# A change to a kernel

A Trainium2 kernel in raw Bass. Each change is traced through the code before it is run; then its result is given, and at the end why.

## The inputs

From the reference program:

~~~python
D_MODEL = 2048
BATCH = 1
SEQ = 256
DEPTH = 1
DEC_BATCH = 8
DEC_SEQ = 16
PAST_LEN = 128
CHUNK = 64
N_META = 16
D_CONV = D_MODEL // 2
CONV_W = 3
D_SSM = D_MODEL // 2
SSM_H = 16
SSM_G = D_SSM // SSM_H
SSM_P = 64
N_EGROUPS = 4
EXPERTS_PER_GROUP = 8
N_EXPERTS = N_EGROUPS * EXPERTS_PER_GROUP
TOP_K_IN_GROUP = 2
D_EXPERT = D_MODEL // 8
EPS = 1e-6
D_IN = 3 * D_CONV + D_SSM + 2 * D_MODEL
DT_MIN = 1e-3
DT_MAX = 1e-1
kernel_name = "gated_conv_s5_hmoe_stream_step"
_drawn_inputs = setup_inputs
def setup_inputs(seed: int = 0) -> dict:
    key = jax.random.key(seed)
    ks = jax.random.split(key, 32)
    f32 = jnp.float32
    nrm = lambda k, shape, scale: jax.random.normal(k, shape, f32) * scale
    n_idx = jnp.arange(SSM_P, dtype=f32)
    log_dt = jax.random.uniform(ks[9], (DEPTH, SSM_G), f32, math.log(DT_MIN), math.log(DT_MAX))
    return {
        "x_prompt": nrm(ks[0], (BATCH, SEQ, D_MODEL), 1.0),
        "x_sample": nrm(ks[1], (DEC_BATCH, DEC_SEQ, D_MODEL), 1.0),
        "state_conv": nrm(ks[2], (DEPTH, DEC_BATCH, CONV_W - 1, D_CONV), 1.0),
        "state_ssm_re": nrm(ks[3], (DEPTH, DEC_BATCH, SSM_G, SSM_P), 0.1),
        "state_ssm_im": nrm(ks[4], (DEPTH, DEC_BATCH, SSM_G, SSM_P), 0.1),
        "meta_tokens": nrm(ks[5], (N_META, D_MODEL), 1.0),
        "norm1": 1.0 + nrm(ks[6], (DEPTH, D_MODEL), 0.02),
        "w_in": nrm(ks[7], (DEPTH, D_MODEL, D_IN), D_MODEL ** -0.5),
        "conv_w": nrm(ks[8], (DEPTH, CONV_W, D_CONV), CONV_W ** -0.5),
        "lam_re": -0.5 + nrm(ks[10], (DEPTH, SSM_G, SSM_P), 0.01),
        "lam_im": math.pi * n_idx + nrm(ks[11], (DEPTH, SSM_G, SSM_P), 0.01),
        "log_dt": log_dt,
        "ssm_b_re": nrm(ks[12], (DEPTH, SSM_G, SSM_P, SSM_H), (2 * SSM_H) ** -0.5),
        "ssm_b_im": nrm(ks[13], (DEPTH, SSM_G, SSM_P, SSM_H), (2 * SSM_H) ** -0.5),
        "ssm_c_re": nrm(ks[14], (DEPTH, SSM_G, SSM_H, SSM_P), (2 * SSM_P) ** -0.5),
        "ssm_c_im": nrm(ks[15], (DEPTH, SSM_G, SSM_H, SSM_P), (2 * SSM_P) ** -0.5),
        "ssm_d": nrm(ks[16], (DEPTH, D_SSM), 1.0),
        "w_glu": nrm(ks[17], (DEPTH, D_SSM, D_SSM), D_SSM ** -0.5),
        "w_conv_out": nrm(ks[18], (DEPTH, D_CONV, D_MODEL), D_CONV ** -0.5),
        "w_ssm_out": nrm(ks[19], (DEPTH, D_SSM, D_MODEL), D_SSM ** -0.5),
        "w_o": nrm(ks[20], (DEPTH, D_MODEL, D_MODEL), D_MODEL ** -0.5),
        "norm2": 1.0 + nrm(ks[21], (DEPTH, D_MODEL), 0.02),
        "w_coarse": nrm(ks[22], (DEPTH, D_MODEL, N_EGROUPS), D_MODEL ** -0.5),
        "w_fine": nrm(ks[23], (DEPTH, D_MODEL, N_EXPERTS), D_MODEL ** -0.5),
        "w_gate": nrm(ks[24], (DEPTH, N_EXPERTS, D_MODEL, D_EXPERT), D_MODEL ** -0.5),
        "w_up": nrm(ks[25], (DEPTH, N_EXPERTS, D_MODEL, D_EXPERT), D_MODEL ** -0.5),
        "w_down": nrm(ks[26], (DEPTH, N_EXPERTS, D_EXPERT, D_MODEL), D_EXPERT ** -0.5),
        "final_norm": 1.0 + nrm(ks[27], (D_MODEL,), 0.02),
    }
def setup_inputs(seed=0):
    import zlib
    import numpy as np
    out = dict(_drawn_inputs(seed))
    spreads = {}
    factors = {}
    for name, (base, spread) in spreads.items():
        noise = np.random.default_rng([zlib.crc32(name.encode()), seed]).standard_normal(out[name].shape)
        drawn = base * np.exp(spread * noise) if base else spread * noise
        out[name] = __import__('jax').numpy.asarray(drawn.astype(out[name].dtype))
    for name, factor in factors.items():
        out[name] = (out[name] * factor).astype(out[name].dtype)
    return out
~~~

## The kernel

This version passes the check below. Parts that the changes do not touch are left out, as marked.

~~~python
from contextlib import ExitStack
import concourse.bass as bass
from concourse import mybir
F32 = mybir.dt.float32
F32R = mybir.dt.float32r
U32 = mybir.dt.uint32
I32 = mybir.dt.int32
ALU = mybir.AluOpType
ACT = mybir.ActivationFunctionType
AX = mybir.AxisListType
P = 128
L = 16
UW = 256
UK = 8
RAW, SPL = 2, 2
MRAW = 6
# ... lines 17 to 23 left out
def build(nc, ins, outs):
# ... lines 25 to 28 left out
    D = w_in.shape[1]
    DH = w_glu.shape[1]
    NB = x_sample.shape[0]
    NPC = (x_prompt.shape[1] + meta.shape[0]) // L
    NCH = NPC + NB
    T = NCH * L
    KD, KH = D // P, DH // P
    NG, NP_, NH = b_re.shape[1], b_re.shape[2], b_re.shape[3]
    NST = NG * NP_ // P
    SPF = NST // KH
    NE = w_gate.shape[1]
    NEG = w_coarse.shape[2]
# ... lines 41 to 43 left out
    Q = 4
    TQ = T // Q
# ... lines 46 to 52 left out
    with ctx:
        def sb(name, shape, dt=F32):
            return ctx.enter_context(nc.sbuf_tensor(name, shape, dt))
        def sem(name):
            return ctx.enter_context(nc.semaphore(name))
        def dram(name, shape, dt=F32):
            return nc.dram_tensor(name, shape, dt, kind="Internal").ap()
        vbuf = dram("vbuf", (T, D))
# ... lines 61 to 81 left out
        stat = sb("stat", [P, 8, Q])
        base = (nc.sbuf_base + 31) // 32 * 32
        end = nc.sbuf_usable_end
        def at(name, off, shape, dt=F32):
            n = 4
            for s in shape[1:]:
                n *= s
            assert base + off + n <= end, (name, base + off + n, end)
            return nc.alloc_sbuf_tensor_at(name, shape, dt, offset=base + off)
        UNIT = UK * UW
        UB = UNIT * 4
        TB = T * 4
        a_raw, a_spl = 0, RAW * UB
        a_u = a_spl + SPL * 2 * UB
        a_m = a_u + 2 * KD * TB
        a_t = a_m + KD * TB
        a_xs = a_t + 2 * KH * TB
        a_st = a_xs + KH * TB
        a_bc = a_st + 2 * KH * TB
# ... lines 101 to 104 left out
        uHL = at("uHL", a_u, [P, 2, KD, T], F32R)
        mrg = at("mrg", a_m, [P, KD, T])
        zp = at("zp", a_m, [P, KH, L + 2, NCH])
        zl = at("zl", a_m + (KH * (L + 2) * NCH * 4 + 63) // 64 * 64, [P, KH, 2, 1 + NB])
        tHL = at("tHL", a_t, [P, 2, KH, T], F32R)
        xs = at("xs", a_xs, [P, KH, T])
        st = at("st", a_st, [P, 2, L, 2, SPF, NCH])
        gHL = at("gHL", a_st, [P, 2, KH, T], F32R)
        BT = at("BT", a_bc, [P, KH, 2, P])
        CT = at("CT", a_bc + KH * 2 * P * 4, [P, KH, 2, SPF, NH])
        AP_ = at("AP_", a_m + (KD - 2) * TB, [P, 2 * LVL, 2, NST])
# ... lines 116 to 122 stand in the diff
        ldrow = at("ldrow", a_p + 512, [P, 2])
        ldx = at("ldx", a_p + 1024, [P, P])
        crow = at("crow", a_p + 1536, [P, 2, KH, P])
# ... lines 126 to 135 left out
        ctc = at("ctc", a_tmp + 2 * TB + 2048, [P, 2, 2, SPF * 32])
        usc = at("usc", a_tmp + 2 * TB + 4096, [P, 2, T])
        a_gt = a_tmp + 4 * TB + 4096
        cvrow = at("cvrow", a_m + 9 * TB + TB // 2, [P, DH])
# ... lines 140 to 161 stand in the diff
        sg = at("sg", a_r, [P, DE])
        act_ = at("act_", a_r + 1024, [P, DE])
        aTH = at("aTH", a_r + 2048, [P, 2, C], F32R)
        aTL = at("aTL", a_r + 2048 + 1024, [P, 2, C], F32R)
        slots = at("slots", a_k, [P, NE, 2], U32)
        idg = at("idg", a_k + 512, [P, 2], U32)
        ids = at("ids", a_k + 544, [P, 2], U32)
        wk = at("wk", a_k + 1024, [P, 2, Q])
# ... lines 170 to 176 stand in the diff
        i8 = rt("i8", 1536, [P, Q, 8], U32)
        lmask = rt("lmask", 1792, [P, Q, EPG, NEG])
        lfg = rt("lfg", 2816, [P, Q, EPG])
# ... lines 180 to 188 left out
        cex = rt("cex", 8704, [P, Q, NEG])
        lst = rt("lst", 9216, [P, P])
        one = rt("one", 9728, [P, P])
# ... lines 192 to 198 stand in the diff
        oaT = at("oaT", a_m + KD * C * 4, [P, 2, C])
        oslots = at("oslots", a_m + KD * C * 4 + 2 * C * 4 + 64, [P, NITEM, 2], U32)
        yk = at("yk", 0, [P, 2, 2, D])
        fnb = at("fnb", 4 * D * 4, [P, D])
        fsq = at("fsq", 5 * D * 4, [P, 2, D])
        PS = ctx.enter_context(nc.psum_tensor("PS", [P, 8, 512], F32))
        B_BU, B_Y, B_TR = 4, 6, 7
        raw_in = [sem(f"raw_in{s}") for s in range(RAW)]
        hi_done, lo_done, unit_used = sem("hi_done"), sem("lo_done"), sem("unit_used")
        grp_done = sem("grp_done")
        dve_read = sem("dve_read")
        sig_done = sem("sig_done")
# ... lines 211 to 225 left out
        ptr_read = sem("ptr_read")
# ... lines 227 to 238 left out
        y_done, y_read = sem("y_done"), sem("y_read")
# ... lines 240 to 242 left out
        gel_done = sem("gel_done")
        yh_done, yl_done = sem("yh_done"), sem("yl_done")
        gp_done, gh_done, gl_done = sem("gp_done"), sem("gh_done"), sem("gl_done")
        mh_done, ml_done = sem("mh_done"), sem("ml_done")
# ... lines 247 to 250 left out
        hT_done, htr, htk_done = sem("hT_done"), sem("htr"), sem("htk_done")
        hrow = [sem("hrow0"), sem("hrow1")]
        res_done, xst_done, wr_done, mg_done = sem("res_done"), sem("xst_done"), sem("wr_done"), sem("mg_done")
        ldx_done, bb_done, ctz, zl_done, f_sq = (sem("ldx_done"), sem("bb_done"), sem("ctz"), sem("zl_done"),
                                                 sem("f_sq"))
        pst = sem("pst")
        xgz = sem("xgz")
# ... lines 258 to 264 stand in the diff
        es_done, pos_done = sem("es_done"), sem("pos_done")
        rt_done = sem("rt_done")
        sc_out = [sem(f"sc_out{n}") for n in range(8)]
        sl_in = sem("sl_in")
        m_in = [sem(f"m_in{s}") for s in range(MRAW)]
        mhi, mlo = sem("mhi"), sem("mlo")
# ... lines 271 to 285 left out
        def ge(eng, s, v):
            if not (isinstance(v, int) and v <= 0):
                eng.wait_ge(s, v)
        class Own:
            def __init__(self, eng, s, start=0):
                self.eng, self.s, self.n, self.base = eng, s, 0, start
            def __call__(self, ins):
                ins.then_inc(self.s, 1)
                self.n += 1
                self.eng.wait_ge(self.s, self.base + self.n)
            def loop(self, start):
                self.base, self.n = start, 0
# ... lines 298 to 301 left out
        n_gl = n_ga + 3 * KD // 2
# ... lines 303 to 306 left out
        g_ga = g_xb + KH // 2
# ... lines 308 to 310 left out
        NH2, ND2 = KH // 2, KD // 2
# ... lines 312 to 337 left out
        def _(sp):
# ... lines 339 to 341 left out
            def load(n, view, k0, col):
# ... lines 343 to 345 left out
                sp.dma_start(raw[:, s, :].rearrange("p (k c) -> p k c", k=UK),
                             view[:, k0:k0 + UK, bass.ds(col * UW, UW)]).then_inc(raw_in[s], 16)
            for g in range(NH2):
                if g == 1:
                    for c, src in enumerate((b_re, b_im)):
                        sp.dma_start(bnat[:, c], src[0].rearrange("(s g) p h -> (g p) s h", g=2)).then_inc(b_in, 16)
                    for c, src in enumerate((c_re, c_im)):
                        for d in range(2):
                            sp.dma_start(crow[:, c, :, d * NP_:(d + 1) * NP_],
                                          src[0].rearrange("(m g) h p -> (g h) m p", g=P // NH)).then_inc(c_in, 16)
# ... lines 356 to 380 left out
            sp.wait_ge(gl_done, NH2)
# ... lines 382 to 385 left out
            cursor = [0]
            def mload(n, src, k):
                s = cursor[0] % MRAW
# ... lines 389 to 403 stand in the diff
            def load_d(n, e):
                for h in range(2):
                    mload(n + h, w_down_v[e][:, :, h * (D // 2):(h + 1) * (D // 2)], 2)
            sp.wait_ge(ml_done, 4)
# ... lines 408 to 421 left out
            sp.wait_ge(rt_done, 1)
# ... lines 423 to 434 left out
            sp.dma_start(fnb[:, :], bcast(final_norm, D)).then_inc(fn_in, 16)
            yv = ybuf.rearrange("(t k) d -> t k d", k=2)
            def store(q):
                sp.wait_ge(f_out, q + 1)
                for j in range(q * JQ, (q + 1) * JQ):
                    for p0, n, dst in rows_of(j, y_prompt[0], y_sample, None):
                        sp.dma_start(dst, htok[p0:p0 + n, q, :]).then_inc(f_st, 16)
            for q in range(Q):
                ge(sp, f_add, q - 1)
                sp.dma_start(yk[0:TQ, q % 2], yv[q * TQ:(q + 1) * TQ]).then_inc(yk_in[q % 2], 16)
# ... lines 445 to 450 left out
        def _(act):
# ... lines 452 to 473 left out
            def bu_prepare(ft, par):
# ... lines 475 to 478 left out
                for half in range(2):
                    p0, c0 = 64 * half, NH * half
# ... lines 481 to 495 left out
            for q in range(Q):
# ... lines 497 to 499 left out
                act.activation(sq[0:TQ, :], xt[0:TQ, q, :], ACT.Square,
                               accum_out=stat[0:TQ, 0, q:q + 1]).then_inc(ss_done, 1)
# ... lines 502 to 505 left out
            for k in range(KD):
                if k == 0:
                    act.wait_ge(ptr_read, 1)
                act.wait_ge(xtr, k + 1)
                act.activation(uHL[:, 0, k, :], PS[:, k % 4, 0:T], ACT.Copy,
                               scale=vecs[:, k:k + 1]).then_inc(uh_done, 1)
# ... lines 512 to 521 left out
            act.wait_ge(dve_read, NH2)
# ... lines 523 to 531 left out
            for g in range(NH2):
                hi(n_xb + 2 * g + 2)
                if g == 1:
                    act.wait_ge(ptr_read, 13)
# ... lines 536 to 540 left out
                act.activation(tHL[:, 0, 2 * g:2 * g + 2, :], tmp[:, :, :], ACT.Copy).then_inc(th_done, 1)
                hi(n_xb + 2 * g + 3)
            act.nop().then_inc(sig_done, 1)
            for g in range(ND2):
                n = n_ga + 3 * g
                hi(n + 2)
                act.wait_ge(unit_used, n + 2)
                ge(act, dve_read, g + g_ga)
# ... lines 549 to 578 stand in the diff
                    act.wait_ge(unit_used, n + 2)
# ... lines 580 to 598 stand in the diff
                if not tail:
                    hi(n + 3)
            w_o_group(0, 0, False)
            w_o_group(0, 1, False)
            with act.Fori(1, ND2 // 2 - 1) as i:
                w_o_group(i, 0, False)
                w_o_group(i, 1, False)
# ... lines 606 to 627 stand in the diff
                cursor[0] += 1
                assert n0 % MRAW == r
# ... lines 630 to 636 stand in the diff
                    act.activation(xTH[:, 4 * b:4 * b + 4, :].rearrange("p k c -> p (k c)"),
                                   PS[:, 2 + b % 2, 0:4 * C], ACT.Copy).then_inc(xh_done, 1)
            def ah(e):
                act.wait_ge(a_tr, e + 1)
                ge(act, dn_done, e)
                act.activation(aTH[:, :, :].rearrange("p k c -> p (k c)"), PS[:, 1, 0:2 * C],
                               ACT.Copy).then_inc(ah_done, 1)
            def y_out(e):
                act.wait_ge(dn_done, e + 1)
                ge(act, yo_out, e * 16)
                act.activation(yo[0:C, :].rearrange("p (n c) -> p n c", n=4), PS[0:C, 4:8, :],
                               ACT.Copy).then_inc(yo_done, 1)
# ... lines 649 to 652 left out
            act.wait_ge(htr, ND2)
            for s in range(4):
                mhi_(s, 0, s)
            xh(0)
# ... lines 657 to 662 stand in the diff
                    y_out(e - 2)
                n0 = 4
                if not last:
# ... lines 666 to 684 left out
            with act.If(over > 0):
                act.nop().then_inc(o_ye, 1)
                with act.Fori(0, (MORE - 1) * NE) as n:
                    act.wait_ge(o_tr, n + 1)
                    act.activation(oxT[:, :, :].rearrange("p (b k) c -> p b (k c)", b=4), PS[:, 2:6, 0:4 * C],
                                   ACT.Copy).then_inc(o_tc, 1)
# ... lines 691 to 693 left out
                    act.activation(oaT[:, :, :].rearrange("p k c -> p (k c)"), PS[:, 1, 0:2 * C],
                                   ACT.Copy).then_inc(o_ac, 1)
                    act.wait_ge(o_dn, n + 1)
                    act.activation(yo[0:C, :].rearrange("p (n c) -> p n c", n=4), PS[0:C, 4:8, :],
                                   ACT.Copy).then_inc(o_ye, 1)
            act.nop()
            for q in range(Q):
# ... lines 701 to 703 left out
                act.activation(fsq[0:TQ, q % 2, :], htok[0:TQ, q, :], ACT.Square,
                               accum_out=stat[0:TQ, 4, q:q + 1]).then_inc(f_ss, 1)
# ... lines 706 to 708 left out
        def _(pe):
            PT = (spH, spL)
            batch = [0]
# ... lines 712 to 753 left out
            def group(n, b, rhs, units=2):
                for u in range(units):
                    products(n + u, b, rhs, u * UK, u == 0, u == units - 1)
# ... lines 757 to 792 left out
            pe.wait_ge(ptr_read, batch[0])
# ... lines 794 to 796 left out
            for i in range(NH2):
                for c in range(2):
                    pe.wait_ge(dve_read, 2 * i + g_cv + c - 1)
# ... lines 800 to 811 left out
            for g in range(ND2):
                n = n_ga + 3 * g
                pe.wait_ge(dve_read, g + g_ga - 1)
# ... lines 815 to 817 left out
                pe.wait_ge(dve_read, g + g_ga)
                ge(pe, tl_done, NH2)
                group(n + 2, 2, tHL, 1)
            pe.wait_ge(y_read, KH)
# ... lines 822 to 826 left out
            for g in range(NH2):
                if g == 0:
                    pe.wait_ge(yl_done, 2)
                    pe.wait_ge(sig_done, ND2 + 1)
                elif g == 1:
# ... lines 832 to 847 stand in the diff
                    ge(pe, htk_done, 2 * g + m - 1)
                    for q in range(Q):
                        ins = pe.transpose(PS[0:TQ, 4 + m, q * P:(q + 1) * P], hT[:, h, m, q * TQ:(q + 1) * TQ],
# ... lines 851 to 858 left out
            def w_o_group(i, h, first):
                g, n = 2 * i + h, n_wo + 4 * i + 2 * h
                if isinstance(g, int) and g == 0:
                    pe.wait_ge(sig_done, 2 * ND2 + NH2 + 1)
                    pe.wait_ge(ml_done, 2)
                elif isinstance(g, int) and g == 1:
                    pe.wait_ge(dve_read, g_ga + 2 * ND2)
# ... lines 866 to 868 left out
                if isinstance(g, int) and g == 0:
                    pe.wait_ge(ml_done, 4)
# ... lines 871 to 874 left out
                pe.wait_ge(xst_done, g + 1)
# ... lines 876 to 879 left out
                ins.then_inc(res_done, 1)
            w_o_group(0, 0, True)
            w_o_group(0, 1, False)
            with pe.Fori(1, ND2 // 2) as i:
# ... lines 884 to 890 stand in the diff
                    pe.matmul(PS[0:TQ, 7, q * NE:(q + 1) * NE], lst[0:TQ, 0:TQ] if r == q else one[0:TQ, 0:TQ],
                              esum[0:TQ, r, :], start=r == 0, stop=r == q)
# ... lines 893 to 906 left out
            def gate_up(e, n0):
                pe.wait_ge(xl_done, e * 4 + 4)
                ge(pe, am_done, e)
                for half in range(2):
                    pe.wait_ge(mlo, n0 + 2 * half + 2)
# ... lines 912 to 917 left out
                    ins.then_inc(gu_full if half else gu_half, 1)
# ... lines 919 to 924 left out
            def down(e, n0):
                pe.wait_ge(al_done, e + 1)
                ge(pe, yo_done, e)
                pe.wait_ge(mlo, n0 + 2)
# ... lines 929 to 979 left out
        def _(dve):
# ... lines 981 to 991 left out
            TT, TS = dve.tensor_tensor, dve.tensor_scalar
            def correct(ft, x):
                par = ft % 2
                cc = Own(dve, d_cc, ft * 4 * (L - 1) + 16 * x)
                shape = [P, 2, SPF, NPC - 1]
# ... lines 997 to 1121 left out
            for c in range(2):
                for b in range(2):
                    dve.wait_ge(ptr, k + 1)
                    for half in range(2):
                        p = slice(64 * half, 64 * half + 64)
                        src = PS[p, 6 + k % 2, :].rearrange("p (f s g h) -> p f s g h", f=4, s=SPF, g=2)[:, :, :, half, :]
# ... lines 1128 to 1166 left out
            dve.wait_ge(dve_read, g_xb)
# ... lines 1168 to 1172 left out
            dve.tensor_copy(zp[:, :, 0:2, NPC:NCH].rearrange("p t k b -> p t b k"),
                            PS[:, 6 + k % 2, 0:2 * NB * KH].rearrange("p (t b k) -> p t b k", t=KH, k=2)).then_inc(d_in, 1)
            dve.wait_ge(d_in, own.n)
            dve.nop().then_inc(ptr_read, 1)
            k += 1
            for g in range(NH2):
# ... lines 1179 to 1190 left out
                dve.wait_ge(unit_used, n + 2)
# ... lines 1192 to 1194 left out
                dve.nop().then_inc(dve_read, 1)
                if g == 0:
                    for b in range(2):
                        dve.wait_ge(ptr, k + 1)
                        dve.tensor_copy(cvrow[0:2 * (1 + NB), 512 * b:512 * (b + 1)],
                                        PS[0:2 * (1 + NB), 6 + k % 2, :]).then_inc(ptr_read, 1)
# ... lines 1201 to 1203 left out
                TT(tHL[:, 1, 2 * g:2 * g + 2, :], tmp[:, :, :], tHL[:, 0, 2 * g:2 * g + 2, :].bitcast(F32),
                   ALU.subtract).then_inc(tl_done, 1)
            dve.wait_ge(out_in, 16 * 4)
            for g in range(ND2):
# ... lines 1208 to 1221 stand in the diff
                    rows = NST if x % 3 == 0 else P
                    ins = dve.tensor_copy(frow[0:rows, x, :], PS[0:rows, 6 + k % 2, P * (x - x0):P * (x - x0 + 1)])
                ins.then_inc(ptr_read, 1)
                k += 1
            for g in range(NH2):
                lo(n_gl + g + 2)
# ... lines 1228 to 1255 stand in the diff
                    dve.tensor_copy(htok[0:TQ, :, bass.ds((2 * g + m2) * P, P)],
                                    PS[0:TQ, 4 + m2, :].rearrange("p (q c) -> p q c", q=Q)).then_inc(htk_done, 1)
            def w_o_group(i, h, first, last):
# ... lines 1259 to 1267 left out
            with dve.Fori(1, ND2 // 2 - 1) as i:
                w_o_group(i, 0, False, False)
                w_o_group(i, 1, False, False)
# ... lines 1271 to 1284 stand in the diff
            TT(cex[t], lg[t, :, 0:NEG], bc(r(0), NEG), ALU.subtract).then_inc(r_arg, 1)
            R(dve.memset(cpad[t], -3.0e38))
            R(dve.tensor_copy(cpad[t, :, 0:NEG], lg[t, :, 0:NEG]))
            for q in range(Q):
                R(dve.max(m8[t, q], cpad[t, q]))
# ... lines 1290 to 1296 stand in the diff
                 oh4[t].unsqueeze(2).to_broadcast([TQ, Q, EPG, NEG]), ALU.mult))
            R(dve.tensor_reduce(lfg[t], lmask[t], AX.X, ALU.add))
            for q in range(Q):
                R(dve.max(v8[t, q], lfg[t, q]))
            TT(r(2), v8[t, :, 1], v8[t, :, 0], ALU.subtract).then_inc(r_arg, 1)
# ... lines 1302 to 1304 left out
            R(dve.tensor_copy(r(5), j8[t, :, 1]))
            for kk in range(2):
                R(dve.scalar_tensor_tensor(out=r(10 + kk), in0=r(1), scalar=float(EPG), in1=r(4 + kk),
# ... lines 1308 to 1320 stand in the diff
                R(TT(ep[t, kk], pos, ek[t, kk], ALU.mult))
                R(dve.tensor_reduce(r(12 + kk), ep[t, kk], AX.X, ALU.add))
            R(dve.tensor_reduce(rs[t, 18, 0:1], PS[t, 7, Q * NE:(Q + 1) * NE], AX.X, ALU.max))
# ... lines 1324 to 1332 left out
            R(dve.scalar_tensor_tensor(out=trow[t].rearrange("p q k -> p k q"), in0=r(12, 14), scalar=float(NITEM),
                                       in1=r(10, 12), op0=ALU.mult, op1=ALU.add))
            for kk in range(2):
# ... lines 1336 to 1354 stand in the diff
                    TT(xTL[:, 4 * b:4 * b + 4, :].rearrange("p k c -> p (k c)"), PS[:, 2 + b % 2, 0:4 * C],
                       xTH[:, 4 * b:4 * b + 4, :].rearrange("p k c -> p (k c)").bitcast(F32),
                       ALU.subtract).then_inc(xl_done, 1)
            def al(e):
                dve.wait_ge(ah_done, e + 1)
                TT(aTL[:, :, :].rearrange("p k c -> p (k c)"), PS[:, 1, 0:2 * C],
                   aTH[:, :, :].rearrange("p k c -> p (k c)").bitcast(F32), ALU.subtract).then_inc(al_done, 1)
# ... lines 1362 to 1411 left out
        def _(pool):
# ... lines 1413 to 1415 left out
            pool.affine_select(out=ident[:, :], in_=ident[:, :], compare_op=ALU.not_equal, fill=1.0, base=0,
                               pattern=[[-1, P]], channel_multiplier=1).then_inc(idn, 1)
# ... lines 1418 to 1429 left out
            with pool.Fori(0, KH // 2) as i:
                for par in range(2):
                    ft = 2 * i + par
                    f = bass.ds(ft * SPF, SPF)
                    for dst, src in zip(coef, (A1, A2)):
                        pool.tensor_copy(dst[:, :, :], src[:, :, f]).then_inc(cf_done, 1)
# ... lines 1436 to 1441 left out
                    for j in range(L):
                        c0 = NPC if j == 0 else 0
# ... lines 1444 to 1448 left out
                    for lv in range(LVL):
                        n = NPC - (1 << lv)
                        t1, t2 = [x[:, 0:2 * SPF * n].rearrange("p (c s h) -> p c s h", c=2, s=SPF) for x in (tA, tB)]
# ... lines 1452 to 1468 stand in the diff
                for kk in range(2):
                    pool.indirect_dma_start(
# ... lines 1471 to 1482 stand in the diff
                                        in_offset=bass.IndirectOffsetOnAxis(ap=idg[0:C, 0:1], axis=0),
                                        bounds_check=T - 1, oob_is_err=False).then_inc(s, 16)
            def scatter(s):
# ... lines 1486 to 1543 left out
~~~

## The check

Each version is built for the chip and then run in the instruction-level simulator with its race detector on. The run must end, and the outputs must be finite and agree with the reference within bounds. A version can fail by a data race, a semaphore race, a deadlock, NaN or inf, wrong values, a read of memory that it has not written, or a refusal by the build. The simulator fills memory that was never written with NaN and refuses most reads of bytes that still belong to an earlier tile.

## Change 1, to the kernel above

~~~diff
--- before.py
+++ after.py
@@ -116,7 +116,6 @@
         assert 2 * LVL * 2 * NST * 4 <= 2 * TB
         xt = at("xt", a_m, [P, Q, D])
         sq = at("sq", a_st, [P, D])
-        mjunk = at("mjunk", 4 * UB, [P, D])
         farc = at("farc", a_st + D * 4, [P, NITEM * 2], U32)
         a_p = (a_m + Q * D * 4 + 63) // 64 * 64
         vrow = at("vrow", a_p, [P, P])
@@ -140,22 +139,26 @@
         assert KH * (L + 2) * NCH * 4 + 640 <= 9 * TB + TB // 2 and 9 * TB + TB // 2 + DH * 4 <= (KD - 2) * TB
         gt = at("gt", a_gt, [P, T])
         frow = at("frow", a_gt, [P, 6, P])
-        xt2 = at("xt2", a_t, [P, Q, D])
-        assert a_t + Q * D * 4 <= a_st + 2 * KH * TB
-        a_h = (a_t + Q * D * 4 + 31) // 32 * 32
-        htok = at("htok", a_h, [P, Q, D])
+        a_h = a_t + Q * D * 4
+        htok = at("htok", a_t, [P, Q, D])
+        xt2 = at("xt2", a_h, [P, Q, D])
+        assert a_h >= a_xs and a_h + Q * D * 4 <= a_bc + 2 * KH * P * 4
         a_w = a_h + Q * D * 4
         hT = at("hT", a_w, [P, 2, 2, T])
         g2b = at("g2b", a_w + 4 * TB, [P, D])
         a_k = a_w + 4 * TB + D * 4
-        mraw = at("mraw", 6 * 2 * UB, [P, MRAW, UNIT])
+        SQ1 = D * 3 // 4
+        mjunk = at("mjunk", a_m, [P, SQ1])
+        mraw_a = at("mraw_a", 6 * 2 * UB, [P, MRAW // 2, UNIT])
+        mraw_b = at("mraw_b", a_h, [P, MRAW // 2, UNIT])
+        mraw = [t[:, x, :] for t in (mraw_a, mraw_b) for x in range(MRAW // 2)]
         M_ORDER = (1, 2, 0, 3, 4, 5)
-        assert 13 * UB >= a_m and 15 * UB <= a_t and 16 * UB <= a_t + 5120 and 18 * UB <= a_t + 24576
+        assert 13 * UB >= a_m and 15 * UB <= a_t
         mH = at("mH", 0, [P, 6, UNIT], F32R)
         mL = at("mL", 6 * UB, [P, 6, UNIT], F32R)
         xTH = at("xTH", a_k + 1152, [P, KD, C], F32R)
         xTL = at("xTL", a_k + 1152 + KD * C * 4, [P, KD, C], F32R)
-        xg = at("xg", a_t + 24576, [P, D])
+        xg = at("xg", a_h + 24576, [P, D])
         assert 24576 + D * 4 <= Q * D * 4
         yo = at("yo", a_w + 4 * TB, [P, D])
         a_r = a_w
@@ -170,7 +173,7 @@
         flag = at("flag", a_k + 1024 + 64, [P, 1], I32)
         wr = at("wr", a_k + 1152, [P, KD, NR])
         xst = at("xst", a_k + 1152 + KD * NR * 4, [P, Q, UW])
-        rt = lambda name, off, shape, dt=F32: at(name, a_t + off, shape, dt)
+        rt = lambda name, off, shape, dt=F32: at(name, a_spl + SPL * UB + off, shape, dt)
         lg = rt("lg", 0, [P, Q, NR])
         cpad = rt("cpad", 1024, [P, Q, 8])
         m8 = rt("m8", 1280, [P, Q, 8])
@@ -192,7 +195,6 @@
         iota_e = rt("iota_e", 10240, [P, NE])
         toki = rt("toki", 10368, [P, Q])
         cnt = rt("cnt", 10496, [P, NE])
-        vst = at("vst", a_t + 13312, [P, 2, D // 2])
         ogu = at("ogu", 0, [P, 2, KD, DE])
         odn = at("odn", 2 * KD * DE * 4, [P, 2, D])
         oxT = at("oxT", a_m, [P, KD, C])
@@ -258,7 +260,9 @@
         lg_done = sem("lg_done")
         g2_in = sem("g2_in")
         h_ss, h_rs = sem("h_ss"), sem("h_rs")
-        v_done, v_out = sem("v_done"), [sem("v_out0"), sem("v_out1")]
+        rn_done = sem("rn_done")
+        g_done = sem("g_done")
+        v_done, v_out = sem("v_done"), sem("v_out")
         r_exp, r_arg = sem("r_exp"), sem("r_arg")
         rdc = sem("rdc")
         cst = sem("cst")
@@ -389,15 +393,14 @@
                 cursor[0] += 1
                 if isinstance(n, int) and n == 2:
                     sp.wait_ge(htr, ND2)
+                    sp.wait_ge(h_ss, 2 * Q)
                 if isinstance(n, int) and n == 3:
-                    sp.wait_ge(rt_done, 1)
-                if isinstance(n, int) and n == 4:
-                    sp.wait_ge(sl_in, 16)
-                if isinstance(n, int) and n == 5:
-                    for v in v_out:
-                        sp.wait_ge(v, 16 * Q)
+                    for q in range(Q):
+                        sp.wait_ge(v_done, q + 1)
+                        sp.dma_start(vbuf[q * TQ:(q + 1) * TQ, :], xt2[0:TQ, q, :]).then_inc(v_out, 16)
+                    sp.wait_ge(v_out, 16 * Q)
                 ge(sp, mlo, n - MRAW + 1)
-                sp.dma_start(mraw[:, M_ORDER[s], :].rearrange("p (k c) -> p k c", k=k), src).then_inc(m_in[s], 16)
+                sp.dma_start(mraw[M_ORDER[s]].rearrange("p (k c) -> p k c", k=k), src).then_inc(m_in[s], 16)
             def load_gu(n, e, half):
                 mload(n, w_gate_v[e][:, half * UK:(half + 1) * UK, :], UK)
                 mload(n + 1, w_up_v[e][:, half * UK:(half + 1) * UK, :], UK)
@@ -549,30 +552,35 @@
                 act.wait_ge(tl_done, NH2)
                 act.activation(tmp[:, :, :], PS[:, 0:2, 0:T], ACT.Sigmoid).then_inc(sig_done, 1)
                 hi(n + 3)
+                if g == ND2 - 1:
+                    act.wait_ge(gel_done, KH)
+                    act.wait_ge(y_done, KH)
+                    for c in range(2):
+                        act.activation(gHL[:, 0, 4 * c:4 * c + 4, :], xs[:, 4 * c:4 * c + 4, :],
+                                       ACT.Copy).then_inc(yh_done, 1)
                 hi(n + 4)
             act.wait_ge(y_done, KH)
             for c0, src in ((0, w_coarse), (NEG, w_fine)):
                 act.dma_start(wr[:, :, c0:c0 + src.shape[2]],
                               src[0].rearrange("(k p) n -> p k n", p=P)).then_inc(wr_in, 16)
-            act.wait_ge(unit_used, n_gl)
-            act.wait_ge(gel_done, KH)
-            for c in range(2):
-                act.activation(tHL[:, 0, 4 * c:4 * c + 4, :], xs[:, 4 * c:4 * c + 4, :], ACT.Copy).then_inc(yh_done, 1)
             for g in range(NH2):
                 act.wait_ge(unit_used, n_gl + g + 1)
+                act.wait_ge(dve_read, g_ga + ND2)
                 ge(act, gp_done, g)
                 b = 2 * (g % 2)
                 act.activation(tmp[:, :, :], PS[:, b:b + 2, 0:T], ACT.Sigmoid).then_inc(sig_done, 1)
                 hi(n_gl + g + 2)
                 act.wait_ge(gp_done, g + 1)
-                act.activation(gHL[:, 0, 2 * g:2 * g + 2, :], xs[:, 2 * g:2 * g + 2, :], ACT.Copy).then_inc(gh_done, 1)
+                act.activation(tHL[:, 0, 2 * g:2 * g + 2, :], xs[:, 2 * g:2 * g + 2, :], ACT.Copy).then_inc(gh_done, 1)
             act.wait_ge(ptr_read, 15)
             for c, (dp, ds_) in enumerate(((nre_p, nre_s), (nim_p, nim_s))):
                 act.dma_start(dp[0].rearrange("b (s g) p -> (b s) (g p)", g=2), frow[0:NST, 3 * c, :]).then_inc(out_in, 16)
                 rows = ds_[0].rearrange("b (s g) p -> (b s) (g p)", g=2)
                 for m in range(2):
                     act.dma_start(rows[m * P:(m + 1) * P, :], frow[:, 3 * c + 1 + m, :]).then_inc(out_in, 16)
-            with act.Fori(0, ND2 // 2) as i:
+            def merged_hi(c):
+                act.activation(uHL[:, 0, 4 * c:4 * c + 4, :], mrg[:, 4 * c:4 * c + 4, :], ACT.Copy).then_inc(mh_done, 1)
+            def gb_so(i, last=False):
                 for h in range(2):
                     n, g = n_gb + 6 * i + 3 * h, 2 * i + h
                     hi(n + 2)
@@ -580,19 +588,32 @@
                     act.wait_ge(mg_done, g + 1)
                     act.activation(tmp[:, :, :], PS[:, 0:2, 0:T], ACT.Sigmoid).then_inc(sig_done, 1)
                     hi(n + 3)
+                    if last and h == 1:
+                        for c in range(3):
+                            merged_hi(c)
+                        act.wait_ge(mg_done, ND2 + 1)
+                        merged_hi(3)
                     hi(n + 4)
-            act.wait_ge(mg_done, ND2 + 1)
-            for c in range(4):
-                act.activation(uHL[:, 0, 4 * c:4 * c + 4, :], mrg[:, 4 * c:4 * c + 4, :], ACT.Copy).then_inc(mh_done, 1)
+            with act.Fori(0, ND2 // 2 - 1) as i:
+                gb_so(i)
+            gb_so(ND2 // 2 - 1, True)
             act.dma_start(g2b[:, :], bcast(norm2[0], D)).then_inc(g2_in, 16)
             act.wait_ge(out_in, 16 * 10)
             act.wait_ge(xt2_in, 16 * 3 * L)
+            def squares(x, c0, c1):
+                for q in range(Q):
+                    ge(act, h_ss, Q * x // 4 + q)
+                    act.activation(mjunk[0:TQ, 0:c1 - c0], htok[0:TQ, q, c0:c1], ACT.Square,
+                                   accum_out=stat[0:TQ, x, q:q + 1]).then_inc(h_ss, 1)
             def w_o_group(i, h, tail):
                 g, n = 2 * i + h, n_wo + 4 * i + 2 * h
                 if not tail:
                     hi(n + 2)
                 ge(act, res_done, g)
                 act.activation(xst[0:TQ], xt2[0:TQ, :, bass.ds(g * UW, UW)], ACT.Copy).then_inc(xst_done, 1)
+                if tail:
+                    act.wait_ge(htk_done, 2 * SQ1 // UW)
+                    squares(0, 0, SQ1)
                 act.wait_ge(res_done, g + 1)
                 ge(act, htr, g - 1)
                 act.activation(hT[:, h], PS[:, 2 * h:2 * h + 2, 0:T], ACT.Copy).then_inc(hT_done, 1)
@@ -606,22 +627,18 @@
             w_o_group(ND2 // 2 - 1, 0, False)
             w_o_group(ND2 // 2 - 1, 1, True)
             act.wait_ge(htk_done, 2 * ND2)
-            for q in range(Q):
-                if q:
-                    act.wait_ge(h_ss, q)
-                act.activation(mjunk[0:TQ, :], htok[0:TQ, q, :], ACT.Square,
-                               accum_out=stat[0:TQ, 0, q:q + 1]).then_inc(h_ss, 1)
+            squares(4, SQ1, D)
             act.wait_ge(h_rs, 1)
             act.activation(stat[0:TQ, 2, :], stat[0:TQ, 1, :], ACT.Sqrt).then_inc(a_in_, 1)
+            act.wait_ge(rn_done, 1)
+            act.wait_ge(g_done, ND2)
+            for q in range(Q):
+                act.activation(xt2[0:TQ, q, :], xt2[0:TQ, q, :], ACT.Copy, scale=stat[0:TQ, 3, q:q + 1]) \
+                    .then_inc(v_done, 1)
             act.wait_ge(r_arg, 1)
             act.activation(cex[0:TQ], cex[0:TQ], ACT.Exp).then_inc(r_exp, 1)
             act.wait_ge(r_arg, 2)
             act.activation(rs[0:TQ, 3, :], rs[0:TQ, 2, :], ACT.Exp).then_inc(r_exp, 1)
-            for m in range(2 * Q):
-                act.wait_ge(v_done, m + 1)
-                q, half = m // 2, m % 2
-                act.dma_start(vbuf[q * TQ:(q + 1) * TQ, half * (D // 2):(half + 1) * (D // 2)],
-                              vst[0:TQ, half, :]).then_inc(v_out[half], 16)
             cursor = [0]
             def mhi_(n0, e, s, free=None):
                 r = cursor[0] % MRAW
@@ -630,7 +647,7 @@
                 act.wait_ge(m_in[r], e * 16 + 16 * ((n0 - r) // MRAW + 1))
                 if free is not None:
                     ge(act, *free)
-                act.activation(mH[:, s, :], mraw[:, M_ORDER[r], :], ACT.Copy).then_inc(mhi, 1)
+                act.activation(mH[:, s, :], mraw[M_ORDER[r]], ACT.Copy).then_inc(mhi, 1)
             def xh(e):
                 for b in range(4):
                     act.wait_ge(xg_tr, e * 4 + b + 1)
@@ -657,6 +674,8 @@
             def body(e, first, second, last):
                 if not first:
                     ah(e - 1)
+                    if second:
+                        act.wait_ge(sl_in, 16)
                     for h in range(2):
                         mhi_(2 + h, e, 4 + h, (dn_done, e - 1))
                 if not (first or second):
@@ -832,16 +851,15 @@
                     pe.wait_ge(dve_read, g_ga + ND2)
                 else:
                     pe.wait_ge(sig_done, ND2 + g)
-                group(n_gl + g, 2 * (g % 2), tHL, 1)
-            pe.wait_ge(ptr_read, batch[0])
-            pe.wait_ge(gl_done, NH2)
+                group(n_gl + g, 2 * (g % 2), gHL, 1)
             with pe.Fori(0, ND2 // 2) as i:
                 for h in range(2):
                     n, g = n_gb + 6 * i + 3 * h, 2 * i + h
                     pe.wait_ge(sig_done, g + ND2 + NH2 + 1)
                     group(n, 0, uHL)
                     pe.wait_ge(dve_read, g + g_ga + ND2)
-                    group(n + 2, 2, gHL, 1)
+                    ge(pe, gl_done, NH2)
+                    group(n + 2, 2, tHL, 1)
             def after(g, h, first, last=False):
                 pe.wait_ge(hT_done, g + 1)
                 for m in range(2):
@@ -884,7 +902,7 @@
                 w_o_group(i, 0, False)
                 w_o_group(i, 1, False)
             after(ND2 - 1, 1, False, True)
-            pe.wait_ge(cst, 6)
+            pe.wait_ge(cst, 4)
             pe.wait_ge(es_done, 1)
             for q in range(Q):
                 for r in range(q + 1):
@@ -1208,14 +1226,15 @@
                 n = n_ga + 3 * g
                 lo(n + 2)
                 lo(n + 3)
+                if g == ND2 - 1:
+                    for c in range(2):
+                        dve.wait_ge(yh_done, c + 1)
+                        TT(gHL[:, 1, 4 * c:4 * c + 4, :], xs[:, 4 * c:4 * c + 4, :], gHL[:, 0, 4 * c:4 * c + 4, :].bitcast(F32),
+                           ALU.subtract).then_inc(yl_done, 1)
                 dve.wait_ge(unit_used, n + 3)
                 dve.wait_ge(sig_done, g + 2)
                 TT(mrg[:, 2 * g:2 * g + 2, :], PS[:, 2:4, 0:T], tmp[:, :, :], ALU.mult).then_inc(dve_read, 1)
                 lo(n + 4)
-            for c in range(2):
-                dve.wait_ge(yh_done, c + 1)
-                TT(tHL[:, 1, 4 * c:4 * c + 4, :], xs[:, 4 * c:4 * c + 4, :], tHL[:, 0, 4 * c:4 * c + 4, :].bitcast(F32),
-                   ALU.subtract).then_inc(yl_done, 1)
             for x0, x1 in ((0, 4), (4, 6)):
                 dve.wait_ge(ptr, k + 1)
                 for x in range(x0, x1):
@@ -1228,28 +1247,36 @@
                 dve.wait_ge(sig_done, ND2 + g + 2)
                 TT(xs[:, 2 * g:2 * g + 2, :], xs[:, 2 * g:2 * g + 2, :], tmp[:, :, :], ALU.mult).then_inc(gp_done, 1)
                 dve.wait_ge(gh_done, g + 1)
-                TT(gHL[:, 1, 2 * g:2 * g + 2, :], xs[:, 2 * g:2 * g + 2, :], gHL[:, 0, 2 * g:2 * g + 2, :].bitcast(F32),
+                TT(tHL[:, 1, 2 * g:2 * g + 2, :], xs[:, 2 * g:2 * g + 2, :], tHL[:, 0, 2 * g:2 * g + 2, :].bitcast(F32),
                    ALU.subtract).then_inc(gl_done, 1)
             dve.wait_ge(wr_in, 32)
             TT(wr[:, :, :], wr[:, :, :], vecs[:, O_N2:O_N2 + KD].unsqueeze(2).to_broadcast([P, KD, NR]),
                ALU.mult).then_inc(wr_done, 1)
             dve.nop().then_inc(mg_done, 1)
-            with dve.Fori(0, ND2 // 2) as i:
+            def merged_lo(c):
+                dve.wait_ge(mh_done, c + 1)
+                TT(uHL[:, 1, 4 * c:4 * c + 4, :], mrg[:, 4 * c:4 * c + 4, :], uHL[:, 0, 4 * c:4 * c + 4, :].bitcast(F32),
+                   ALU.subtract).then_inc(ml_done, 1)
+            def gb_so(i, last=False):
                 for h in range(2):
                     n, g = n_gb + 6 * i + 3 * h, 2 * i + h
                     lo(n + 2)
                     lo(n + 3)
+                    if last and h == 1:
+                        for c in range(3):
+                            merged_lo(c)
                     dve.wait_ge(unit_used, n + 3)
                     dve.wait_ge(sig_done, g + ND2 + NH2 + 2)
                     TT(tmp[:, :, :], PS[:, 2:4, 0:T], tmp[:, :, :], ALU.mult).then_inc(dve_read, 1)
                     dve.wait_ge(dve_read, g + g_ga + ND2 + 1)
                     TT(mrg[:, bass.ds(2 * g, 2), :], mrg[:, bass.ds(2 * g, 2), :], tmp[:, :, :],
                        ALU.add).then_inc(mg_done, 1)
+                    if last and h == 1:
+                        merged_lo(3)
                     lo(n + 4)
-            for c in range(4):
-                dve.wait_ge(mh_done, c + 1)
-                TT(uHL[:, 1, 4 * c:4 * c + 4, :], mrg[:, 4 * c:4 * c + 4, :], uHL[:, 0, 4 * c:4 * c + 4, :].bitcast(F32),
-                   ALU.subtract).then_inc(ml_done, 1)
+            with dve.Fori(0, ND2 // 2 - 1) as i:
+                gb_so(i)
+            gb_so(ND2 // 2 - 1, True)
             def rows_out(g):
                 for m2 in range(2):
                     dve.wait_ge(hrow[m2], g + 1)
@@ -1271,14 +1298,16 @@
             w_o_group(ND2 // 2 - 1, 0, False, False)
             w_o_group(ND2 // 2 - 1, 1, False, True)
             rows_out(ND2 - 1)
-            dve.wait_ge(h_ss, Q)
+            R = Own(dve, rdc)
+            dve.wait_ge(h_ss, 2 * Q)
+            R(TT(stat[0:TQ, 0, :], stat[0:TQ, 0, :], stat[0:TQ, 4, :], ALU.add))
             TS(stat[0:TQ, 1, :], stat[0:TQ, 0, :], 1.0 / D, EPS, ALU.mult, ALU.add).then_inc(h_rs, 1)
             dve.wait_ge(a_in_, Q + 1)
-            R = Own(dve, rdc)
             t = slice(0, TQ)
             r = lambda a, b=None: rs[t, a, :] if b is None else rs[t, a:b, :]
             bc = lambda ap, n: ap.unsqueeze(2).to_broadcast([TQ, Q, n])
-            R(dve.reciprocal(stat[t, 3, :], stat[t, 2, :]))
+            dve.reciprocal(stat[t, 3, :], stat[t, 2, :]).then_inc(rn_done, 1)
+            dve.wait_ge(rn_done, 1)
             dve.wait_ge(htr, ND2)
             R(TT(lg[t], PS[t, 6, 0:Q * NR].rearrange("p (q n) -> p q n", q=Q), bc(stat[t, 3, :], NR), ALU.mult))
             R(dve.tensor_reduce(r(0), lg[t, :, 0:NEG], AX.X, ALU.max))
@@ -1290,7 +1319,7 @@
             for q in range(Q):
                 R(dve.max_index(i8[t, q], m8[t, q], cpad[t, q]))
             R(dve.tensor_copy(r(1), i8[t, :, 0]))
-            dve.wait_ge(cst, 6)
+            dve.wait_ge(cst, 4)
             iot = lambda n: iota_e[t, 0:n].unsqueeze(1).to_broadcast([TQ, Q, n])
             R(TT(oh4[t], iot(NEG), bc(r(1), NEG), ALU.is_equal))
             R(TT(lmask[t], lg[t, :, NEG:].rearrange("p q (g e) -> p q e g", g=NEG),
@@ -1308,13 +1337,6 @@
                                            op0=ALU.mult, op1=ALU.add))
                 R(TT(ek[t, kk], iot(NE), bc(r(10 + kk), NE), ALU.is_equal))
             TT(esum[t], ek[t, 0], ek[t, 1], ALU.add).then_inc(es_done, 1)
-            dve.wait_ge(r_exp, 2)
-            R(dve.tensor_reduce(r(6), cex[t], AX.X, ALU.add))
-            R(dve.reciprocal(r(7), r(6)))
-            R(TS(r(8), r(3), 1.0, None, ALU.add))
-            R(dve.reciprocal(r(9), r(8)))
-            R(TT(wk[t, 0, :], r(9), r(7), ALU.mult))
-            R(TT(wk[t, 1, :], wk[t, 0, :], r(3), ALU.mult))
             dve.wait_ge(pos_done, 1)
             pos = PS[t, 7, 0:Q * NE].rearrange("p (q e) -> p q e", q=Q)
             for kk in range(2):
@@ -1336,19 +1358,19 @@
                 R(dve.tensor_copy(tval[t, :, kk, 0], toki[t, :]))
                 R(TS(tval[t, :, kk, 1], toki[t, :], 2.0, float(kk), ALU.mult, ALU.add))
             dve.nop().then_inc(rt_done, 1)
-            dve.wait_ge(g2_in, 16)
-            for m2 in range(2 * Q):
-                q, half = m2 // 2, m2 % 2
-                ge(dve, v_out[half], 16 * q)
-                c = slice(half * (D // 2), (half + 1) * (D // 2))
-                dve.scalar_tensor_tensor(out=vst[t, half, :], in0=htok[t, q, c], scalar=stat[t, 3, q:q + 1],
-                                         in1=g2b[t, c], op0=ALU.mult, op1=ALU.mult).then_inc(v_done, 1)
+            dve.wait_ge(r_exp, 2)
+            R(dve.tensor_reduce(r(6), cex[t], AX.X, ALU.add))
+            R(dve.reciprocal(r(7), r(6)))
+            R(TS(r(8), r(3), 1.0, None, ALU.add))
+            R(dve.reciprocal(r(9), r(8)))
+            R(TT(wk[t, 0, :], r(9), r(7), ALU.mult))
+            R(TT(wk[t, 1, :], wk[t, 0, :], r(3), ALU.mult))
             cursor = [0]
             def mlo_(n0, e, s):
                 rr = cursor[0] % MRAW
                 cursor[0] += 1
                 dve.wait_ge(mhi, e * 6 + n0 + 1)
-                TT(mL[:, s, :], mraw[:, M_ORDER[rr], :], mH[:, s, :].bitcast(F32), ALU.subtract).then_inc(mlo, 1)
+                TT(mL[:, s, :], mraw[M_ORDER[rr]], mH[:, s, :].bitcast(F32), ALU.subtract).then_inc(mlo, 1)
             def xl(e):
                 for b in range(4):
                     dve.wait_ge(xh_done, e * 4 + b + 1)
@@ -1452,17 +1474,23 @@
                         a1, a2 = [cpow[:, 2 * lv + x, :, :].unsqueeze(3).to_broadcast([P, 2, SPF, n]) for x in (0, 1)]
                         steps(k, t1, t2, st[:, par, L - 1, :, :, 0:n], a1, a2, st[:, par, L - 1, :, :, 1 << lv:NPC])
                     pool.nop().then_inc(loc_done, 1)
-            pool.wait_ge(res_done, ND2)
-            pool.memset(one[:, :], 1.0).then_inc(cst, 1)
-            pool.iota(iota_e[:, :], pattern=[[1, NE]], base=0, channel_multiplier=0,
-                      allow_small_or_imprecise_dtypes=True).then_inc(cst, 1)
-            pool.iota(toki[:, :], pattern=[[TQ, Q]], base=0, channel_multiplier=1,
-                      allow_small_or_imprecise_dtypes=True).then_inc(cst, 1)
-            pool.wait_ge(cst, 3)
-            pool.affine_select(out=lst[:, :], in_=one[:, :], compare_op=ALU.is_gt, fill=0.0, base=0,
-                               pattern=[[1, P]], channel_multiplier=-1).then_inc(cst, 1)
-            pool.memset(xg[:, :], 0.0).then_inc(cst, 1)
-            pool.memset(cnt[:, :], 0.0).then_inc(cst, 1)
+            pool.wait_ge(g2_in, 16)
+            for g in range(ND2):
+                if g == ND2 - 1:
+                    pool.wait_ge(res_done, ND2)
+                    pool.memset(one[:, :], 1.0).then_inc(cst, 1)
+                    pool.iota(iota_e[:, :], pattern=[[1, NE]], base=0, channel_multiplier=0,
+                              allow_small_or_imprecise_dtypes=True).then_inc(cst, 1)
+                    pool.iota(toki[:, :], pattern=[[TQ, Q]], base=0, channel_multiplier=1,
+                              allow_small_or_imprecise_dtypes=True).then_inc(cst, 1)
+                    pool.wait_ge(cst, 3)
+                    pool.affine_select(out=lst[:, :], in_=one[:, :], compare_op=ALU.is_gt, fill=0.0, base=0,
+                                       pattern=[[1, P]], channel_multiplier=-1).then_inc(cst, 1)
+                c = slice(g * UW, (g + 1) * UW)
+                pool.wait_ge(htk_done, 2 * g + 2)
+                pool.wait_ge(xst_done, g + 1)
+                TT(xt2[0:TQ, :, c], htok[0:TQ, :, c], g2b[0:TQ, c].unsqueeze(1).to_broadcast([TQ, Q, UW]),
+                   ALU.mult).then_inc(g_done, 1)
             pool.wait_ge(tab_ok, 16)
             pool.wait_ge(rt_done, 1)
             for q in range(Q):
@@ -1471,12 +1499,13 @@
                         out=tab[:, :], out_offset=bass.IndirectOffsetOnAxis(ap=trow[0:TQ, q, kk:kk + 1], axis=0),
                         in_=tval[0:TQ, q, kk, :], in_offset=None, bounds_check=C * NITEM - 1,
                         oob_is_err=False).then_inc(sc_out[2 * q + kk], 16)
+            pool.wait_ge(v_out, 16 * Q)
+            pool.memset(xg[:, :], 0.0).then_inc(xgz, 1)
+            pool.wait_ge(xgz, 1)
             for x in range(8):
                 pool.wait_ge(sc_out[x], 16)
             pool.dma_start(slots[0:C, :, :], tab.rearrange("(s i) v -> s i v", i=NITEM)[:, 0:NE, :]).then_inc(sl_in, 16)
             pool.wait_ge(sl_in, 16)
-            for half in range(2):
-                pool.wait_ge(v_out[half], 16 * Q)
             def gather(s):
                 pool.nop().then_inc(pl, 1)
                 pool.indirect_dma_start(out=xg[0:C, :], out_offset=None, in_=vbuf[:, :],
~~~

### Trace

1. Hunks in order.
 - mjunk leaves 4*UB. htok moves to a_t and xt2 to a_h. mjunk is `[P, 1536]` at a_m. mraw splits into mraw_a (6*2*UB) and mraw_b (a_h). xg goes to a_h+24576. rt scratch goes to a_spl+SPL*UB. vst is dropped.
 - rn_done and g_done are added, and v_out becomes one semaphore.
 - SP mload: new waits at n=2, and vbuf stores at n=3.
 - ACT: yh goes into gHL inside the last ga group. gh goes into tHL. The last gb group is peeled with the merged_hi calls. Squares are split. xt2 is scaled in place. sl_in is waited in body(1).
 - PE: gHL/tHL swap, `ptr_read` wait removed, `gl_done` wait moved, cst 6 becomes 4.
 - DVE: mirrors of these. The wk arithmetic moves behind rt_done, and the vst loop goes.
 - Pool: a g2b product over xt2. The cnt memset goes, and the xg memset moves behind v_out.

2. Bytes. T=400, TB=1600, UB=8192. a_spl=16384, a_u=49152, a_m=100352, a_t=125952, a_xs=151552, a_st=164352, a_bc=189952. a_h=125952+32768=158720, so a_w=191488, as before. htok is 125952..158720 and xt2 is 158720..191488. Both asserts hold (191488 <= 198144). No top address grows.

3. Does the early xt2 load hit live data? It covers the tail of xs, gHL and 1536 bytes of BT. SP waits `sp.wait_ge(gl_done, NH2)` first. gl_done 4 follows gh_done 4, which follows ACT's `unit_used, n_gl + g + 1`, so the gHL products are finished, and the xs readers too. BT belongs to the earlier state phase. Closed.

4. Writing gHL in ga group 7: st shares exactly those 25600 bytes. ACT waits `gel_done, KH` and `y_done, KH` first. The lines producing these and saving the final states are left out. st holds only two `par` halves for eight ft, so the states transposed to frow must live in another buffer. No printed read of st remains after y_done 8, though an unseen save for ft 6 or 7 cannot be excluded.
 Can it deadlock? ACT's yh comes before DVE's last mrg multiply without needing it. No cycle shows.

5. Writing tHL in gl: PE's ga product with tHL precedes unit n_gl in PE order, and ACT waits `unit_used, n_gl + g + 1`. tmp was read by DVE's ga multiply; the new `act.wait_ge(dve_read, g_ga + ND2)` covers it. DVE's lo half waits gh_done.

6. PE loses `ptr_read, batch[0]`. Banks 6 and 7 are next written in after(). ACT waits `ptr_read, 15` before its gb loop, and PE's gb g=1 waits sig_done 14, which ACT increments only after that wait. The w_o phase is later still, so the order survives. `ge(pe, gl_done, NH2)` stands before the first tHL read.

7. Peeled gb, g=7. `mg_done, g + 1` = 8 is one nop plus blocks 0..6. merged_hi 0..2 needs rows 0..11, blocks 0..5, so it is ready. uHL is overwritten after `unit_used, n + 2`, when both uHL units are consumed. merged_hi(3) waits mg_done 9, which DVE gives before its merged_lo(3). DVE's merged_lo 0..2 wait mh_done 1..3, issued by ACT before its mg_done 9 wait. No cycle. The loops run i=0..2 then 3, so counts are unchanged.

8. Squares. At g=7 ACT has already issued xst_done 8, then waits htk_done 12 (rows_out 0..5). PE's transposes for group 5 need hT_done 6, long given. The last weight units were split in the g=6 trip, so ACT owes DVE nothing. The interior of DVE's w_o_group is left out. mjunk 100352..106496 lies in dead mrg. h_ss waits run 0..3 and then 4..7, serialising mjunk. Columns 0..1535 and 1536..2047 sum to D. DVE waits h_ss 8 and adds through R before TS.

9. mraw loads. n=0 takes slot 1, 106496..114688, starting exactly where mjunk ends; n=1 takes 114688..122880. Both follow ml_done 4. n=2 takes 98304..106496, behind htr 8 and h_ss 8. n=3 to 5 take 158720..183296, behind v_out 64. The four stores share v_out, but both waiters want the full 64, so a partial count cannot pass.

10. Pool product. Column block g needs htk_done 2g+2 (both 128-column halves) and xst_done g+1 (ACT's xt2 read finished). Operands are SBUF, legal for GpSimd. g2_in is waited. ACT waits rn_done and g_done 8 before scaling xt2, and SP waits v_done q+1. Value: h*norm2*rstd, as before. yo overlays g2b only after g_done.

11. rt scratch now ends below 32768+13312=46080, in the lo split buffers and later mH slots 4 and 5. First writer: Pool's `one` memset, after res_done 8, when all w_o products are complete. First mH write there: body(1), after ah(0) and sl_in 16. sl_in covers scatter reads. But does the moved wk arithmetic still read cex or rs then? It precedes mlo_ in DVE order with R waits, and ah(0) needs a_tr 1, which needs gate/up of expert 0, hence DVE's mlo. Ordered. Slots 0..3 end at 32768, clear of rt.

12. cst: one, iota_e, toki and lst make 4, matching both waits. The cnt memset has gone with no printed cnt reader; the omitted routing lines might read it. xg 183296..191488 is xt2's q=3, and its memset waits v_out 64; `xgz` is waited before gather. xgz was already declared, and no printed line else uses it.

13. wk after rt_done: r_exp 2 is given by ACT after v scaling, which needs Pool's g_done and DVE's rn_done, both before rt_done. No loop of waits. trow and tval do not use wk. R's count is neutral: one added, one reciprocal taken out.

14. Weighing. No printed line shows a fault. The riskiest new access is the gHL write over st in the last ga group, closed by `act.wait_ge(y_done, KH)` as far as shown; an unseen state save there would make a race. The next is rt under mH, closed by ah(0) and `sl_in, 16`. The forecast is a pass.

Verdict before the run: it passes the check (chance of passing: 75 in 100).

### Result

The version passed the check.

## Why change 1 passed

A near version failed with a data race:

~~~text
RaceCondition: Single-core race (core 0)
WRITE(tmp_76) without proper synchronization with prior op READ(tmp_76) which is DVE instruction #793, but this WRITE is only synchronized with DVE instructions through #792.
Prior Instruction I-7906 : DVE TensorTensor wait:S[sig_done]>=9 out=[dt.float32@mrg_53_set+5600:[[6400, 128], [1, 800]]] in=[dt.float32@PS_set+1024:[[4096, 128], [512, 2], [1, 400]], dt.float32@tmp_76_set:[[800, 128], [1, 800]]] op=AluOpType.mult  update:S[dve_read]++1
[cut]
~~~

From that version to this one:

~~~diff
--- before.py
+++ after.py
@@ -566,4 +566,5 @@
             for g in range(NH2):
                 act.wait_ge(unit_used, n_gl + g + 1)
+                act.wait_ge(dve_read, g_ga + ND2)
                 ge(act, gp_done, g)
                 b = 2 * (g % 2)
~~~

The tightest spot is the hand-over of `tmp` from the ga phase to the gl phase. DVE's last ga multiply reads `tmp`; ACT's first gl `Sigmoid` then overwrites it. In the kernel before the change, DVE issued the yl subtractions after that multiply, and PE's `pe.wait_ge(yl_done, 2)` stood ahead of the first gl product, so ACT's wait on `unit_used` most likely carried the order.

The change moves those subtractions ahead of the multiply. `yl_done` then says nothing about it, and `sig_done, ND2 + 1` counts only ACT's own work. The added `act.wait_ge(dve_read, g_ga + ND2)` restores the order, because the multiply itself increments `dve_read`.

The near version lacks exactly that line. Its message names the read: DVE #793 waits `sig_done` >= 9, which is g + 2 at g = 7, and writes `mrg` at 5600 = 14 × 400. The write is ordered only through #792, likely the last yl subtraction. The text is cut before naming the writer; it is likely ACT's gl sigmoid at g = 0.

The rule comes from the message: a rewrite must be synchronized with the prior read, not merely with an earlier instruction on that engine.

On a chip. No chip run of this version is shown, and a pass in the simulator leaves that open.

The trace in hindsight. The forecast was right. Step 5 decided it: it names `tmp`, DVE's ga multiply as its reader, and the new `dve_read` wait as the cover. It does not say that the old order most likely ran through `yl_done`. One statement in step 6 is not borne out by the printed code: the printed lines of `after()` write banks 4 and 5, and the first printed write of bank 7 is the `lst`/`one` matmul behind the last `after()`. That matmul comes later still, so the step's conclusion stands. Step 4 rested on left-out lines for the producers of `y_done` and `gel_done` and the state save, step 8 on the left-out interior of DVE's `w_o_group`, and step 12 on left-out routing lines for `cnt`. The simulator pass settles these for the checker: gHL over `st` did not race, the early squares did not hang, and dropping the `cnt` memset left no unwritten read. Step 4 ranked as riskiest in step 14 was not the spot the near version broke.

To carry over. When work that signals another engine is moved ahead of a buffer's last read on the same engine, check whether that signal also ordered the buffer's next overwrite, and find a wait on the read itself that replaces it.
